# A change to a kernel

A Trainium2 kernel in Tile. Each change is traced through the code before it is run; then its result is given, and at the end why.

## The inputs

From the reference program:

~~~python
D_MODEL = 2048
BATCH = 1
SEQ = 256
DEPTH = 2
HEAD_DIM = 128
ROT_DIM = HEAD_DIM // 4
ROPE_THETA = 500000.0
NORM_EPS = 1e-6
D_FF = 4 * D_MODEL
D_PLE = 256
N_A_LAYERS = DEPTH // 2
N_B_LAYERS = DEPTH - N_A_LAYERS
QBLOCK = 128
NEG_INF = -1e30
FORCE_SCORE = 1e9
TINY = 1e-20
DILATED_GROUPS = ((128, 1), (512, 4), (2048, 16))
HEADS_PER_GROUP_A = D_MODEL // (2 * HEAD_DIM)
NSA_HEADS = D_MODEL // HEAD_DIM
NSA_KV_GROUPS = 4
CMP_LEN = 32
CMP_STRIDE = 16
CMP_HIDDEN = 2 * HEAD_DIM
SLC_LEN = 64
SLC_TOP_N = 16
WIN_LEN = 512
N_NSA_BRANCH = 3
kernel_name = "yoco_dilated_nsa_hybrid"
_drawn_inputs = setup_inputs
def setup_inputs(seed: int = 0) -> dict:
    key = jax.random.key(seed)
    ks = jax.random.split(key, 24)
    f32 = jnp.float32
    def nrm(k, shape, fan_in, scale=1.0):
        return jax.random.normal(k, shape, f32) * (scale * fan_in ** -0.5)
    def gain(k, shape):
        return 1.0 + 0.02 * jax.random.normal(k, shape, f32)
    GA = len(DILATED_GROUPS)
    a_in_cols = 3 * GA * HEADS_PER_GROUP_A * HEAD_DIM
    a_out_rows = HEADS_PER_GROUP_A * HEAD_DIM
    b_q_cols = NSA_HEADS * HEAD_DIM + N_NSA_BRANCH * NSA_HEADS
    kv_cols = 6 * NSA_KV_GROUPS * HEAD_DIM
    return {
        "x": jax.random.normal(ks[0], (BATCH, SEQ, D_MODEL), f32),
        "p": jax.random.normal(ks[1], (DEPTH, BATCH, SEQ, D_PLE), f32),
        "a_w_in": nrm(ks[2], (N_A_LAYERS, D_MODEL, a_in_cols), D_MODEL),
        "a_w_out": nrm(ks[3], (N_A_LAYERS, a_out_rows, D_MODEL), a_out_rows),
        "b_w_qg": nrm(ks[4], (N_B_LAYERS, D_MODEL, b_q_cols), D_MODEL),
        "b_w_out": nrm(ks[5], (N_B_LAYERS, NSA_HEADS * HEAD_DIM, D_MODEL), NSA_HEADS * HEAD_DIM),
        "kv_norm_g": gain(ks[6], (D_MODEL,)),
        "w_kv_shared": nrm(ks[7], (D_MODEL, kv_cols), D_MODEL),
        "cmp_pe_k": 0.1 * jax.random.normal(ks[8], (CMP_LEN, HEAD_DIM), f32),
        "cmp_w1_k": nrm(ks[9], (CMP_LEN * HEAD_DIM, CMP_HIDDEN), CMP_LEN * HEAD_DIM),
        "cmp_w2_k": nrm(ks[10], (CMP_HIDDEN, HEAD_DIM), CMP_HIDDEN, 2.0),
        "cmp_pe_v": 0.1 * jax.random.normal(ks[11], (CMP_LEN, HEAD_DIM), f32),
        "cmp_w1_v": nrm(ks[12], (CMP_LEN * HEAD_DIM, CMP_HIDDEN), CMP_LEN * HEAD_DIM),
        "cmp_w2_v": nrm(ks[13], (CMP_HIDDEN, HEAD_DIM), CMP_HIDDEN, 2.0),
        "attn_norm_g": gain(ks[14], (DEPTH, D_MODEL)),
        "mlp_norm_g": gain(ks[15], (DEPTH, D_MODEL)),
        "mlp_w1": nrm(ks[16], (DEPTH, D_MODEL, D_FF), D_MODEL),
        "mlp_w2": nrm(ks[17], (DEPTH, D_FF, D_MODEL), D_FF, 0.5),
        "ple_norm_g": gain(ks[18], (DEPTH, D_MODEL)),
        "ple_w_gate": nrm(ks[19], (DEPTH, D_MODEL, D_MODEL), D_MODEL),
        "ple_w_proj": nrm(ks[20], (DEPTH, D_PLE, D_MODEL), D_PLE, 0.5),
        "final_norm_g": gain(ks[21], (D_MODEL,)),
    }
def setup_inputs(seed=0):
    import zlib
    import numpy as np
    out = dict(_drawn_inputs(seed))
    spreads = {}
    factors = {'kv_norm_g': 6.148,
     'cmp_pe_k': 4.098,
     'attn_norm_g': 6.448,
     'mlp_norm_g': 3.634,
     'ple_norm_g': 64.0,
     'final_norm_g': 7.596,
     'cmp_pe_v': 8.0}
    for name, (base, spread) in spreads.items():
        noise = np.random.default_rng([zlib.crc32(name.encode()), seed]).standard_normal(out[name].shape)
        drawn = base * np.exp(spread * noise) if base else spread * noise
        out[name] = __import__('jax').numpy.asarray(drawn.astype(out[name].dtype))
    for name, factor in factors.items():
        out[name] = (out[name] * factor).astype(out[name].dtype)
    return out
~~~

## The kernel

This version passes the check below. Parts that the changes do not touch are left out, as marked.

~~~python
import math
from contextlib import ExitStack
import numpy as np
import concourse.bass as bass
import concourse.tile as tile
from concourse import mybir
from concourse._compat import with_exitstack
F32 = mybir.dt.float32
F32R = mybir.dt.float32r
AF = mybir.ActivationFunctionType
ALU = mybir.AluOpType
P = 128
D = 2048
T = 256
KT = D // P
# ... lines 16 to 22 left out
HB = 16
GB = 4
NFB = 4
CH = 1024
ROPE_SWAP = [(j + 16) % 32 for j in range(32)]
WARM_UP = 9
UNIT_AHEAD = (0, 1, 2, 4, 5)
# ... lines 30 to 35 stand in the diff
def halved(ap):
# ... lines 37 to 49 stand in the diff
        got, self.steps = self.steps, kept
        return got
    def advance(self):
        started, self.waiting = self.waiting, []
        going = []
        for g in self.active + started:
            try:
                (self.after if next(g) == "tensor" else going).append(g)
# ... lines 58 to 61 left out
        after, self.after = self.after, []
        for g in after:
            self.begin(g)
    def until(self, cond):
        for _ in range(100):
# ... lines 67 to 70 left out
        raise RuntimeError("a step waits for what no earlier step makes")
    def begin(self, g):
        try:
            next(g)
            self.active.append(g)
        except StopIteration:
            pass
# ... lines 78 to 83 stand in the diff
                g = fn()
                if g is not None:
                    self.begin(g)
                continue
            starting = at < KT // 2
            if starting:
# ... lines 90 to 105 stand in the diff
            self.finish_tensor()
            at += 1
        self.until(lambda: not self.active and not self.waiting)
@with_exitstack
def kernel_body(ctx: ExitStack, tc: tile.TileContext, a: dict, out: bass.AP):
    nc = tc.nc
    ctx.enter_context(tc.manual_schedule())
    prog = Program()
    const = ctx.enter_context(tc.tile_pool(name="const", bufs=1))
    xpool = ctx.enter_context(tc.tile_pool(name="x", bufs=1))
    stat = ctx.enter_context(tc.tile_pool(name="stat", bufs=2))
    tmp = ctx.enter_context(tc.tile_pool(name="tmp", bufs=2))
# ... lines 118 to 120 left out
    pspool = ctx.enter_context(tc.tile_pool(name="ps", bufs=1, space=bass.MemoryType.PSUM))
    cur = {}
    def open_pool(key):
        es = ExitStack()
        cur[key] = es.enter_context(tc.tile_pool(name=key, reuse_waits="tile", bufs=1))
        cur[key + "/es"] = es
    def close_pool(key):
        cur.pop(key)
        cur.pop(key + "/es").close()
    def bank():
        return pspool.tile([P, 512], F32, tag="mm", name="mm", bufs=4)
# ... lines 132 to 139 left out
    def banks2():
        return pspool.tile([P, 2, 512], F32, tag="at", name="at", bufs=2)
# ... lines 142 to 154 left out
    def gain(gi, k):
        return xg0[:, 2 * T + k:2 * T + k + 1] if gi == G_ATTN else gains[:, gi, k:k + 1]
    def load_x(j, order="xTA"):
        nc.sync.dma_start(xp[j], a[order][:, j * 2 * T:(j + 1) * 2 * T])
    def load(n, src):
        t = wpool.tile([P, CH], F32, tag="raw", name="raw", bufs=RAW_BUFS)
        for c in pieces(n) if n == 0 else [slice(0, CH)]:
            nc.sync.dma_start(t[:, c], src[:, c])
        if n < KT // 2 - 1:
            load_x(n + 1)
# ... lines 165 to 180 stand in the diff
                x_a0[1] = early[0]
        return lo
    early = []
    class Norm:
        def __init__(self):
            self.acc, self.n, self.done, self.r, self.col = None, 0, 0, None, None
        def square(self, k, eng=None):
            s = stat.tile([P, T], F32, tag="acc", name="acc") if self.n == 0 else \
                tmp.tile([P, T], F32, tag="sq", name="sq", bufs=3)
# ... lines 190 to 201 left out
        def column(self, parts, ps=None):
# ... lines 203 to 228 left out
        def factor(self, roped=False, rows=False):
# ... lines 230 to 244 left out
            if roped:
                yield
                self.rc = stat.tile([P, T], F32, tag="rc", name="rc", bufs=1)
                self.rs = stat.tile([32, T], F32, tag="rs", name="rs", bufs=1)
# ... lines 249 to 255 left out
    def split_hi(k, gi, eng=None):
# ... lines 257 to 265 left out
    def split_x(k, gi, to, eng=None):
# ... lines 267 to 269 left out
        to[k] = t
    def renorm(k, gi, to, norm):
# ... lines 272 to 274 left out
        split_lo(t, k, gi)
        to[k] = t
        norm.add(s)
    def have(acts, k):
        prog.until(lambda: acts[k] is not None)
        return acts[k]
    def mm_tiles(hi, lo, tiles, run=1):
        for n in range(0, len(tiles), run):
            for ps, col, rhs, first, last in tiles[n:n + run]:
                nc.tensor.matmul(ps, hi[:, col:col + P], rhs, start=first, stop=False)
# ... lines 285 to 293 stand in the diff
    def four_banks():
        parity[0] ^= 1
        if parity[0]:
            return [bank() for _ in range(4)]
        return [p[:, i, :] for p in (banks2(), banks2()) for i in range(2)]
    def delayed(g, n):
        for _ in range(n):
            yield
        yield from g
    def quad(src, nk, acts, done, hooks=None, single_ring=False, late=False, twos=()):
        st = []
        for c in range(nk // 2):
            def step(hi, lo, c=c):
                if c == 0:
                    st.extend([bank() for _ in range(4)] if single_ring else four_banks())
                for i in range(2):
                    have(acts, 2 * c + i)
                mm_tiles(hi, lo, [(st[f], i * 512 + f * P, acts[2 * c + i], 2 * c + i == 0, 2 * c + i == nk - 1)
                                  for f in range(4) for i in range(2)], 2 if c in twos else 1)
                if c < nk // 2 - 1:
                    return []
                return [delayed(done(f, st[f]), f // 2 if late else 0) for f in range(4)]
# ... lines 316 to 318 left out
    def single(src, acts, done, mid=(), ring=bank, twos=()):
        st = []
        for c in range(2):
            def step(hi, lo, c=c):
                if c == 0:
                    st.append(ring())
                tiles = []
                for i in range(8):
                    k = 8 * c + i
                    tiles.append((st[0], i * P, have(acts, k), k == 0, k == KT - 1))
                mm_tiles(hi, lo, tiles, 2 if c in twos else 1)
                return [done(st[0])] if c else []
            prog.chunk(src(c), step)
            if c == 0:
                for fn in mid:
                    prog.op(fn)
    def two_banks(mm):
        if mm:
# ... lines 337 to 342 stand in the diff
            def step(hi, lo, c=c):
                if c == 0:
                    if whole:
                        parity[0] ^= 1
                        st.extend([parity[0], two_banks(parity[0])])
                        st[:] = st[1] + st[:1]
                    else:
                        st.extend(two_banks(ring is bank))
                for i in range(2):
# ... lines 352 to 359 stand in the diff
                        nc.tensor.matmul(st[j], *parts[j][i], start=k == i == 0, stop=k == kt - 1 and i == 2)
                if c < kt // 2 - 1:
                    return []
                return [done(*st)] if whole else [done(j, st[j]) for j in range(2)]
            prog.chunk(src(c), step)
            for fn in (hooks or {}).get(c, ()):
                prog.op(fn)
    def to_head(ps, norm, dst, roped, mark, late=0, lo=None):
        t = sum_halves(ps)
        for _ in range(1 + late):
# ... lines 370 to 406 left out
    def taken_late(f, g, ops=()):
        both = [by_chunk(prog.collect(p)) for p in (f, g)]
        for c in range(0, KT // 2, 2):
            if c == KT // 2 - 2:
                for fn in ops:
                    prog.op(fn)
            for steps in both:
                prog.steps += steps[c] + steps[c + 1]
    def out_proj(src, nk, oT, gi, to, norm, hooks, twos, close):
        def normed(k):
            return renorm(k, gi, to, norm)
        def feature_done(f, ps):
            add_to_x(f, ps)
            yield
            yield from normed(f)
        def new(n):
            return cur["T"].tile([P, D // 2], F32, tag=n, name=n, bufs=1)
        def row_done(q, ps0, ps1, mm):
            y = new("y").rearrange("p (j c) -> p j c", j=2)
# ... lines 426 to 432 stand in the diff
        def chunks(q):
            return lambda c: src[q * (nk // 2) + c]
        quad(chunks(0), nk, oT, feature_done, hooks, True, True, twos)
        prog.op(lambda: parity.__setitem__(0, 1))
        for q in range(1, 4):
            token_major(chunks(q), oT, lambda *ps, q=q: row_done(q, *ps),
                        {2: [close, lambda: open_pool("T")]} if q == 1 else None, whole=True, kt=nk)
# ... lines 440 to 447 stand in the diff
        next(g)
        yield
        yield
        next(g, None)
        yield
        yield
        return w
# ... lines 455 to 459 left out
    def in_pairs(make, q):
        for n in (0, 2):
            gs = [make(4 * q + n + i) for i in range(2)]
            for g in gs:
                next(g)
            yield
            for g in gs:
                next(g, None)
# ... lines 468 to 497 stand in the diff
            if b == 0:
                y[q] = row_tile()
            for j, ps in enumerate((ps0, ps1)):
                if b:
                    nc.vector.tensor_add(y[q][:, j], ps, y[q][:, j])
                else:
                    nc.scalar.copy(y[q][:, j], ps)
# ... lines 505 to 537 stand in the diff
        return cur["h"].tile([P, 2, 512], F32, tag="y", name="y", bufs=4)
    def load_p(layer, to):
        for k in range(2):
            s = cur["h"].tile([P, T], F32, tag="ps", name="ps", bufs=1)
            nc.gpsimd.dma_start(s, a["pT"][layer][:, k * T:(k + 1) * T])
            t = cur["h"].tile([P, 2 * T], F32R, tag="pg", name="pg", bufs=2)
            yield
            yield from split_to(t, s)
            to[k] = t
    def ple(layer, pg, xg, norm, nxt, norm2, last):
# ... lines 548 to 550 left out
        def rows_done(q, ps0, ps1, mm):
            pj[q] = row_tile()
            for j, ps in enumerate((ps0, ps1)):
                nc.scalar.copy(pj[q][:, j], ps)
            return
            yield
        def gate_rows(q, ps0, ps1, mm):
            while norm.col is None:
                yield
            t = cur["j"].tile([P, 2, 512], F32, tag="t", name="t", bufs=1)
            for j, ps in enumerate((ps0, ps1)):
# ... lines 562 to 568 stand in the diff
            yield from in_pairs(squared if last or q < 2 else lambda k: renorm(k, G_KV, nxt, norm2), q)
        def squared(k):
            s = norm2.square(k)
            if last:
                nc.scalar.activation(x[k], x[k], AF.Identity, scale=gains[:, G_FIN, k:k + 1])
# ... lines 574 to 580 left out
        def last_quad(pt):
            kept, ps, xt = [], {}, {}
            halves = [slice(0, T), slice(T, 2 * T)]
            col = {}
            def row(j, k):
                hi, lo = kept[k // 2]
                xk, c = have(xg, k), slice(k % 2 * 512, k % 2 * 512 + 512)
                xh, xl = xk[:, j * P:(j + 1) * P], xk[:, T + j * P:T + (j + 1) * P]
                nc.tensor.matmul(ps[j], xh, hi[:, c], start=k == 0, stop=False)
                nc.tensor.matmul(ps[j], xl, hi[:, c], start=False, stop=False)
                nc.tensor.matmul(ps[j], xh, lo[:, c], start=False, stop=k == KT - 1)
# ... lines 592 to 595 left out
            def sums():
                prog.until(lambda: norm2.done == KT - 4)
                col["ps"] = banks2()
                norm2.column([norm2.acc], col["ps"][:, 1, :])
                for n in ("sv", "sz", "sy", "col"):
                    col[n] = stat.tile([P, 2], F32, tag=n, name=n, bufs=2 if n == "col" else 1)
                both = stat.tile([P, 4], F32, tag="sw", name="sw", bufs=1)
                col["sw"], col["ss"] = both[:, :2], both[:, 2:]
                nc.vector.tensor_scalar(col["sw"], col["ps"][:, 1, :2], 1.0 / D, EPS, op0=ALU.mult, op1=ALU.add)
# ... lines 605 to 616 left out
            def factor(j):
                s, w, v, z, y, r = (col[n][:, j:j + 1] for n in ("ss", "sw", "sv", "sz", "sy", "col"))
                nc.vector.scalar_tensor_tensor(v, s, 1.0 / D, w, op0=ALU.mult, op1=ALU.add)
                nc.vector.tensor_scalar_mul(v, v, 0.5)
                nc.vector.reciprocal(y, z)
                nc.vector.scalar_tensor_tensor(y, y, v, r, op0=ALU.mult, op1=ALU.add)
                nc.vector.reciprocal(r, y)
                return r
            def by_feature(n, rb):
# ... lines 626 to 628 left out
                o, src = outs[q], xp[n].rearrange("p (f t) -> p f t", f=2)[:, :, :P]
# ... lines 630 to 633 left out
            def finish():
# ... lines 635 to 645 left out
                nc.vector.scalar_tensor_tensor(o, xn, r, gain_row["row"], op0=ALU.mult, op1=ALU.mult)
# ... lines 647 to 652 left out
                turned = [turn(1, 0, banks2()[:, 0, :])] + [turn(1, q, bank()) for q in (1, 2)]
# ... lines 654 to 670 left out
                        nc.vector.scalar_tensor_tensor(o, xn, r, gain_row["row"], op0=ALU.mult, op1=ALU.mult)
# ... lines 672 to 675 left out
            for c in range(KT // 2):
                def step(hi, lo, c=c):
                    if c == 0:
                        ps[0], xt[0], ps[1], xt[1] = (bank() for _ in range(4))
                    kept.append((hi, lo))
                    for k in (2 * c, 2 * c + 1):
                        row(0, k)
                    if 0 < c < 4:
                        for k in (2 * c - 2, 2 * c - 1):
                            row(1, k)
                    if c == 5:
                        sums()
                    if c == KT // 2 - 1:
                        finish()
                    return []
                prog.chunk(a["w_gate"][layer * 32 + 24 + c], step)
        def gate_done(k, ps):
# ... lines 693 to 695 left out
            while norm.r is None:
                yield
            nc.vector.tensor_mul(t, t, norm.rb)
# ... lines 699 to 701 left out
            nc.vector.tensor_mul(t, t, pj[k])
            nc.vector.tensor_add(x[k], x[k], t)
            yield
# ... lines 705 to 711 stand in the diff
                pj[4 * q + f] = t
                return
                yield
            if q == 3 and last:
                pt = {}
                def pt_done(j, ps):
                    pt[j] = keep()
                    nc.scalar.copy(pt[j], ps)
# ... lines 720 to 730 left out
            hooks = {4: [lambda: norm.factor(rows=not last)]} if q == 0 else \
                {c: [lambda k=k: split_x(k, G_KV, nxt) for k in (2 * c, 2 * c + 1)] for c in range(4)} if q == 3 else {}
            if q < by_row:
# ... lines 734 to 736 left out
                if q == 1:
                    taken_late(*units)
                elif q:
# ... lines 740 to 742 left out
            quad(gate, KT, xg, lambda f, ps, q=q: gate_done(4 * q + f, ps), hooks)
    n_a0, n_m0, n_p0, n_b1, n_m1, n_p1, n_fin = (Norm() for _ in range(7))
    x_a0, x_m0, x_p0, x_kv, x_a1, x_m1, x_p1 = (new_x() for _ in range(7))
    def start0():
# ... lines 747 to 752 stand in the diff
        cur["mA"] = pa.tile([P, 2, 2 * T], F32, name="mA")
    def tables():
        nc.sync.dma_start(gains, a["gains"])
# ... lines 756 to 768 left out
        s = f32(cur["OA"].tile([P, 2 * T], F32R, tag="oT", name="oT", bufs=HA)) if j else total
# ... lines 770 to 779 left out
    def qk_done(h, i, ps):
# ... lines 781 to 788 left out
        yield from to_head(ps, n_a0, qk[h][:, s * T:(s + 1) * T] if i % 3 else None, True, mark,
                           lo=None if i % 3 else [split[h, i // 3][:, p] for p in range(2)])
    def v_done(u, j, ps):
# ... lines 792 to 797 left out
        v, col = va[u], n_a0.col[:, j:j + 1]
# ... lines 799 to 888 left out
        o = cur["OA"].tile([P, 2 * T], F32R, tag="oT", name="oT", bufs=HA)
# ... lines 890 to 893 left out
    def v_unit(u, hooks=None, ring=bank, first=False):
        token_major(lambda c: a["w_v"][u * 8 + c], x_a0, lambda j, ps: v_done(u, j, ps), hooks, ring, first=first)
    hooks = {c: [lambda k=k: start_x(k) for k in (2 * c + 2, 2 * c + 3)] for c in range(7)}
# ... lines 897 to 899 left out
    for h in range(HA):
# ... lines 901 to 917 left out
        elif u:
            v_unit(u)
    out_proj(a["w_oA"], HA, oT, G_MLP, x_m0, n_m0,
             {0: [lambda: a_pv(HA - 2, True)], 1: [lambda: a_pv(HA - 1, True)]}, (0, 2), lambda: close_pool("A"))
    def plain_rope():
        nc.sync.dma_start(ropeC, a["ropeC"])
# ... lines 924 to 930 stand in the diff
    kvt, zt = {}, {}
    def start1():
        while x_kv[KT - 1] is None or n_b1.r is None:
# ... lines 934 to 939 stand in the diff
            kvt["k", g] = k_tile()
        open_pool("B")
        pb = cur["B"]
# ... lines 943 to 973 left out
    KW = 16 + 2 * T
    def k_tile():
        return cur["O"].tile([P, 2 * KW + 32], F32R, tag="ko", name="ko", bufs=GB)
    def o_tile(h):
        if h == 0:
            return kvt["o0"]
        if h < HB // 2:
            return cur["O"].tile([P, 2 * T], F32R, tag="ob", name="ob", bufs=HB // 2)
        if h >= HB - 4:
            return xap.tile([P, 2 * T], F32R, tag="xa", name="xa")
        g, at = ((0, 0), (0, 2 * T), (1, 2 * T - 64), (2, 2 * T - 128))[h - HB // 2]
# ... lines 985 to 991 left out
    def raw_quad(n, i, hooks=None, twos=()):
        def done(f, ps):
            def mark():
                ready[n] = ready.get(n, 0) + 1
            yield from to_head(ps, n_b1, lambda: zt[n][:, f * T:(f + 1) * T], False, mark, f)
        quad(lambda c: a["w_kv"][i * 8 + c], KT, x_kv, done, hooks, twos=twos)
    def key_unit(n, i, which, at, hooks=None):
        def done(ps0, ps1, mm):
            while "zf" not in zt:
                yield
            w = yield from turned((ps0, ps1), lambda m: zt[at[m]])
            for g in range(GB):
# ... lines 1004 to 1010 stand in the diff
                nc.vector.tensor_mul(k4, src, c4)
                nc.vector.stream_shuffle(sh4, src[:32], ROPE_SWAP)
                nc.vector.tensor_mul(sh4, sh4, s4)
                nc.vector.tensor_add(k4[:32], k4[:32], sh4)
                yield
                t2 = k4.rearrange("p j a r -> p j (a r)")
                nc.scalar.copy(kt_blocks(g, 0, which), t2)
                yield
                nc.vector.tensor_sub(kt_blocks(g, 1, which), t2, f32(kt_blocks(g, 0, which)))
        token_major(lambda c: a["w_kv"][i * 8 + c], x_kv, done, hooks, whole=True)
    def value_unit(n, i, hooks=None):
        def done(j, ps):
            col = n_b1.col[:, j:j + 1]
            if (n, 0) not in kvt:
                value_tiles(n, cur["S"])
            if j:
                nc.scalar.activation(kvt[n, 1], ps, AF.Identity, scale=col)
            else:
                v = kvt[n, 0]
                nc.scalar.activation(v[:, 0], ps, AF.Identity, scale=col)
                yield
                nc.vector.scalar_tensor_tensor(v[:, 1], ps, col, f32(v[:, 0]), op0=ALU.mult, op1=ALU.subtract)
            ready[n, j] = True
        token_major(lambda c: a["w_kv"][i * 8 + c], x_kv, done, hooks, banks2)
    def z_group(n, b):
        prog.until(lambda: ready.get("r" + n) == GB)
        raw, pe, z = zt["r" + n], zt["pe_" + n], zt["z", b % 2]
        zf = zt["zf"][:, b % 2 * 480:(b % 2 + 1) * 480].rearrange("p (g n l) -> p g n l", g=GB, l=8)
        part = list(raw.ap[0])
# ... lines 1040 to 1051 left out
    def compress(n, ring, then):
        st = []
        for c in range(8):
            def step(hi, lo, c=c):
                b = c // 2
                prog.until(lambda: ("z", n, b) in ready)
                z = zt["z", b % 2]
                if c == 0:
                    st.append(ring()[:, :256])
                for i in range(4):
                    zl = z[:, 4 * (c % 2) + i].rearrange("p a g n -> p (a g n)")
                    cols = slice(i * 256, (i + 1) * 256)
                    nc.tensor.matmul(st[0], zl, hi[:, cols], start=c == 0 and i == 0, stop=False)
                    nc.tensor.matmul(st[0], zl, lo[:, cols], start=False, stop=c == 7 and i == 3)
                return [gelu(n, st[0])] if c == 7 else []
            prog.chunk(a["w_c1"][(0 if n == "k" else 8) + c], step)
            if c % 2 == 1:
                m, b = (n, c // 2 + 2) if c < 5 else (then, c // 2 - 2)
# ... lines 1070 to 1076 stand in the diff
            yield
        yield "tensor"
# ... lines 1079 to 1086 stand in the diff
        nc.vector.tensor_mul(t, y, t)
        yield
        nc.scalar.activation(t, t, AF.Tanh, scale=math.sqrt(2.0 / math.pi))
# ... lines 1090 to 1095 left out
        ps = bank()
# ... lines 1097 to 1110 left out
        ps = bank()
# ... lines 1112 to 1126 left out
        ps = bank()
# ... lines 1128 to 1136 left out
        ps = bank()
# ... lines 1138 to 1172 left out
    def gates(hi, lo):
        def go():
# ... lines 1175 to 1196 left out
            for j in range(2):
                nc.scalar.activation(kvt["gs"][:, j], ps[:, j * 64:(j + 1) * 64], AF.Sigmoid,
                                     scale=n_b1.col[:, j:j + 1])
# ... lines 1200 to 1219 left out
    def b_scores(h, ring=bank):
# ... lines 1221 to 1229 left out
        for qp, kp, go, end in ((0, 0, True, False), (1, 0, False, False), (0, 1, False, True)):
            q0, q1 = (q[:, qp * T + j * P:qp * T + (j + 1) * P] for j in range(2))
# ... lines 1232 to 1235 left out
        ps = cur["S"]
        p = ps.tile([P, 3 * T], F32, tag="p", name="p", bufs=2)
        nm = ps.tile([P, 6], F32, tag="nm", name="nm", bufs=3)
        sums = ps.tile([P, 3, 2], F32, tag="sums", name="sums", bufs=3)
# ... lines 1240 to 1243 left out
        parts = ((0, ce[:, :16], first[:, :16], kvt["mc"][:, 0, 0, :]),
# ... lines 1245 to 1249 left out
        for i, dst, src, mask in parts:
# ... lines 1251 to 1254 left out
        for i, dst, src, mask in parts:
# ... lines 1256 to 1279 left out
        for i, src in enumerate((p[:, :P], p[:, T:T + P], p[:, P:T], p[:, 2 * T:2 * T + P],
                                 p[:, T + P:2 * T], p[:, 2 * T + P:], f32(pc))):
# ... lines 1282 to 1294 left out
    pairs = {}
# ... lines 1296 to 1310 left out
    for h in range(HB):
        mid = [lambda h=h: b_pv(h - 4)] if h >= 4 else []
        if h >= 3:
            mid.append(lambda h=h: b_transpose(h - 3))
# ... lines 1315 to 1318 left out
    hooks = {0: [lambda: b_pv(HB - 4, True), lambda: b_transpose(HB - 3)],
             1: [lambda: b_scores(HB - 1, banks2)],
             2: [lambda: b_pv(HB - 3, True), lambda: b_transpose(HB - 2)],
# ... lines 1322 to 1337 stand in the diff
def _feature_major(v):
    k = v.shape[1]
    return v.T.reshape(k // P, P, -1).transpose(1, 0, 2).reshape(P, -1)
def _order():
    return np.arange(T).reshape(T // 4, 2, 2).transpose(1, 0, 2).ravel()
def _tables():
    f = np.float32
    inv = f(500000.0) ** (-np.arange(16, dtype=f) * f(2.0 / 32))
    t = np.arange(T)
# ... lines 1347 to 1352 left out
    order = _order()
# ... lines 1354 to 1361 left out
    halves = [slice(j * P, (j + 1) * P) for j in range(2)]
# ... lines 1363 to 1370 left out
def _layout(i):
# ... lines 1372 to 1374 left out
    a["pT"] = np.stack([_feature_major(i["p"][l, 0]) for l in range(2)])
    gains = [i["attn_norm_g"][0], i["attn_norm_g"][1], i["mlp_norm_g"][0], i["mlp_norm_g"][1],
             i["ple_norm_g"][0], i["ple_norm_g"][1], i["kv_norm_g"], i["final_norm_g"]]
    a["gains"] = np.stack([g.reshape(KT, P).T for g in gains], 1)
    a["xg0"] = np.concatenate([a["xTA"][:, :2 * T], a["gains"][:, G_ATTN]], 1)
    w = i["a_w_in"][0].reshape(D, 3, NGA, HA, DH)
    a["w_qk"] = _singles(w[:, :2].transpose(0, 3, 1, 2, 4).reshape(D, -1))
    v = w[:, 2]
# ... lines 1383 to 1389 stand in the diff
    a["w_proj"] = np.concatenate([_quads(i["ple_w_proj"][l]) for l in range(2)])
    a["w_kv"] = _quads(i["w_kv_shared"])
    qg = i["b_w_qg"][0]
    a["w_q"] = _singles(qg[:, :HB * DH])
    gate = np.concatenate([qg[:, HB * DH:], np.zeros((D, 64 - 3 * HB), np.float32)], 1)
    a["w_g"] = gate.reshape(KT, P, 64).transpose(1, 0, 2).reshape(P, CH)
    a["w_oB"] = _quads(i["b_w_out"][0])
    a["w_c1"] = np.concatenate([i[n].reshape(8, 4, P, 256).transpose(0, 2, 1, 3).reshape(8, P, CH)
# ... lines 1398 to 1419 left out
~~~

## The check

Each version is built for the chip and then run in the instruction-level simulator with its race detector on. The run must end, and the outputs must be finite and agree with the reference within bounds. A version can fail by a data race, a semaphore race, a deadlock, NaN or inf, wrong values, a read of memory that it has not written, or a refusal by the build. The simulator fills memory that was never written with NaN and refuses most reads of bytes that still belong to an earlier tile. Tile gives a tile its slot at its first write; tiles of one tag take their slots in the order in which the code first writes them, while other ready work may be reordered; a deadlock over slots is found when the kernel is built.

## Change 1, to the kernel above

~~~diff
--- before.py
+++ after.py
@@ -30,6 +30,7 @@
 DMA_AHEAD = 7
 SPLIT_AHEAD = 3
 RAW_BUFS, HI_BUFS, LO_BUFS = 4, 6, 5
+MIXED = (2, 5)
 G_ATTN, G_MLP, G_PLE, G_KV, G_FIN = 0, 2, 4, 6, 7
 def f32(ap):
     return ap.bitcast(F32)
@@ -37,13 +38,16 @@
     return ap.rearrange("p (h a s) -> p a h s", h=2, s=2)
 def plain(ap):
     return ap.rearrange("p (a h s) -> p a h s", h=2, s=2)
+class Part:
+    def __init__(self, src=None, make=None, cols=None, held=0):
+        self.src, self.make, self.cols, self.held = src, make, cols, held
 class Program:
     def __init__(self):
         self.steps, self.active, self.waiting, self.after = [], [], [], []
     def op(self, fn):
         self.steps.append((None, fn))
     def chunk(self, src, fn):
-        self.steps.append((src, fn))
+        self.steps.append((src if isinstance(src, Part) else Part(src), fn))
     def collect(self, fn):
         kept, self.steps = self.steps, []
         fn()
@@ -78,6 +82,7 @@
     def run(self, load, copy, sub):
         srcs = [s for s, _ in self.steps if s is not None]
         raw, hi, lo = {}, {}, {}
+        held = []
         loaded = at = copied = subbed = 0
         for src, fn in self.steps:
             if src is None:
@@ -90,16 +95,22 @@
                 self.advance()
             ahead = max(0, min(SPLIT_AHEAD, at - KT // 2 + 2))
             while loaded < len(srcs) and loaded <= at + DMA_AHEAD:
-                if loaded >= RAW_BUFS and loaded - RAW_BUFS >= subbed:
-                    break
-                raw[loaded] = load(loaded, srcs[loaded])
+                if srcs[loaded].make is None:
+                    if len(held) >= RAW_BUFS and held[-RAW_BUFS] >= subbed:
+                        break
+                    raw[loaded] = load(loaded, srcs[loaded].src)
+                    held.append(loaded + srcs[loaded].held)
                 loaded += 1
             while copied < loaded and copied <= at + ahead + (ahead > 0):
-                hi[copied] = copy(copied, raw[copied])
+                if srcs[copied].make is not None:
+                    raw[copied] = srcs[copied].make(raw, copied)
+                hi[copied] = copy(copied, raw[copied], srcs[copied].cols)
                 copied += 1
             while subbed < copied and subbed <= at + ahead:
-                lo[subbed] = sub(subbed, raw.pop(subbed), hi[subbed])
+                lo[subbed] = sub(subbed, raw[subbed], hi[subbed], srcs[subbed].cols)
                 subbed += 1
+            for n in [n for n in raw if n + srcs[n].held < subbed]:
+                del raw[n]
             if not starting:
                 self.advance()
             self.waiting += fn(hi.pop(at), lo.pop(at)) or []
@@ -165,16 +176,16 @@
         return t
     def pieces(n):
         return [slice(0, CH // 2), slice(CH // 2, CH)] if n < 2 else [slice(0, CH)]
-    def copy(n, t):
+    def copy(n, t, cols):
         hi = wpool.tile([P, CH], F32R, tag="hi", name="whi", bufs=HI_BUFS)
-        for i, c in enumerate(pieces(n)):
+        for i, c in enumerate(pieces(n) if cols is None else [cols]):
             nc.scalar.copy(hi[:, c], t[:, c])
             if n == i == 0:
                 early.append(split_hi(1, G_ATTN))
         return hi
-    def sub(n, t, hi):
+    def sub(n, t, hi, cols):
         lo = wpool.tile([P, CH], F32R, tag="lo", name="wlo", bufs=LO_BUFS)
-        for i, c in enumerate(pieces(n)):
+        for i, c in enumerate(pieces(n) if cols is None else [cols]):
             nc.vector.tensor_sub(lo[:, c], t[:, c], f32(hi)[:, c])
             if n == i == 0:
                 split_lo(early[0], 1, G_ATTN)
@@ -285,9 +296,9 @@
             for ps, col, rhs, first, last in tiles[n:n + run]:
                 nc.tensor.matmul(ps[:, :T], lo[:, col:col + P], rhs[:, :T], start=False, stop=last)
     def sum_halves(ps):
-        s = tmp.tile([P, T], F32, tag="es", name="es", bufs=4)
+        s = cur["E"].tile([P, T], F32, tag="es", name="es", bufs=4)
         nc.scalar.copy(s, ps[:, :T])
-        t = tmp.tile([P, T], F32, tag="et", name="et", bufs=7)
+        t = cur["E"].tile([P, T], F32, tag="et", name="et", bufs=7)
         nc.vector.tensor_add(t, ps[:, T:], s)
         return t
     parity = [0]
@@ -337,6 +348,104 @@
             return [bank(), bank()]
         b = banks2()
         return [b[:, 0, :], b[:, 1, :]]
+    def by_token(xg, j):
+        hi, lo = xg if isinstance(xg, tuple) else (xg[:, :T], xg[:, T:])
+        return hi[:, j * P:(j + 1) * P], lo[:, j * P:(j + 1) * P]
+    def terms(xh, xl, wh, wl):
+        return [(xh, wh), (xl, wh), (xh, wl)]
+    def pair_major(src, order, acts, forms, sums, done, hooks=None):
+        c_banks, aux = [None, None], {}
+        touched = {}
+        uses = {"q0": [("c", 0, 0), ("c", 0, 1)], "q1": [("c", 1, 0), ("c", 1, 1)],
+                "a": ["P1", ("c", 1, 0)], "b": [("c", 0, 0)], "t": ["Q5", "Q7"], "u": ["R6", ("c", 0, 1)]}
+        items = [it for o in order for it in
+                 ([(f"q{o[0]}", o[1])] if len(o) == 2 else [(n, o[0]) for n in "abtu"])]
+        last = {}
+        for n, (kind, c) in enumerate(items):
+            for b in uses[kind]:
+                last[b] = n
+        at_end = {j: max(last["c", j, 0], last["c", j, 1]) for j in range(2)}
+        aux_end = max([last[b] for b in ("P1", "Q5", "Q7", "R6") if b in last], default=None)
+        def bank_of(b):
+            if isinstance(b, tuple):
+                if c_banks[b[1]] is None:
+                    c_banks[b[1]] = banks2()
+                return c_banks[b[1]][:, b[2], :]
+            if b not in aux:
+                aux[b] = bank()
+            return aux[b]
+        def product(n, b, w, hi, lo, xh, xl, end=True):
+            wh, wl = hi[:, w * 512:(w + 1) * 512], lo[:, w * 512:(w + 1) * 512]
+            ps = bank_of(b)
+            for i, (x_, w_) in enumerate(terms(xh, xl, wh, wl)):
+                nc.tensor.matmul(ps, x_, w_, start=b not in touched, stop=end and last[b] == n and i == 2)
+                touched[b] = True
+        def step(n, kind, c):
+            def go(hi, lo):
+                if kind[0] == "q":
+                    j = int(kind[1])
+                    for i in range(2):
+                        for h in range(2):
+                            product(n, ("c", j, h), i, hi, lo, *by_token(have(acts, 2 * c + i), h), end=i == 1)
+                else:
+                    f = have(forms, c)
+                    form = lambda i: (f[:, 0, i * P:(i + 1) * P], f[:, 1, i * P:(i + 1) * P])
+                    x1, x2 = acts[2 * c], acts[2 * c + 1]
+                    if kind == "a":
+                        product(n, "P1", 0, hi, lo, *by_token(x1, 0))
+                        product(n, ("c", 1, 0), 1, hi, lo, *form(3))
+                    elif kind == "b":
+                        product(n, ("c", 0, 0), 1, hi, lo, *by_token(x2, 0))
+                    elif kind == "t":
+                        product(n, "Q5", 0, hi, lo, *form(0))
+                        product(n, "Q7", 1, hi, lo, *form(1))
+                    else:
+                        product(n, "R6", 0, hi, lo, *form(2))
+                        product(n, ("c", 0, 1), 1, hi, lo, *by_token(x2, 1))
+                ends = []
+                if n == aux_end:
+                    ends.append(sums(aux))
+                for j in range(2):
+                    if n == at_end[j]:
+                        ends.append(done(j, c_banks[j]))
+                return ends
+            return go
+        def make_t(raw, n):
+            t = cur["z"].tile([P, CH], F32, tag="ts", name="ts", bufs=1)
+            a, b = raw[n - 2], raw[n - 1]
+            halves = lambda v: v.rearrange("p (i n) -> p i n", i=2)
+            nc.vector.tensor_add(halves(t), halves(a), b[:, None, :512].to_broadcast([P, 2, 512]))
+            return t
+        def make_u(raw, n):
+            a, b, t = raw[n - 3], raw[n - 2], raw[n - 1]
+            nc.vector.tensor_add(b[:, :512], t[:, :512], a[:, 512:])
+            nc.vector.tensor_add(b[:, 512:], b[:, :512], b[:, 512:])
+            return b
+        for n, (kind, c) in enumerate(items):
+            part = Part(src(int(kind[1]), c)) if kind[0] == "q" else \
+                {"a": lambda: Part(src(0, c), held=3), "b": lambda: Part(src(1, c), cols=slice(512, CH), held=2),
+                 "t": lambda: Part(make=make_t, held=1), "u": lambda: Part(make=make_u)}[kind]()
+            prog.chunk(part, step(n, kind, c))
+            for fn in (hooks or {}).get(n, ()):
+                prog.op(fn)
+    def x_forms(k, gi, to):
+        u = [tmp.tile([P, T], F32, tag="sq", name="sq", bufs=3) for _ in range(3)]
+        for i in range(2):
+            nc.scalar.activation(u[i], x[k + i], AF.Identity, scale=gain(gi, k + i))
+        yield
+        a, b, s = u
+        nc.vector.tensor_sub(s[:, :P], a[:, P:], b[:, P:])
+        nc.vector.tensor_sub(s[:, P:], a[:, :P], a[:, P:])
+        nc.vector.tensor_sub(a[:, :P], a[:, :P], s[:, :P])
+        nc.vector.tensor_sub(b[:, :P], b[:, :P], a[:, :P])
+        f = cur["z"].tile([P, 2, 2 * T], F32R, tag="xf", name="xf", bufs=2)
+        parts = ((slice(0, T), s), (slice(T, T + P), a[:, :P]), (slice(T + P, 2 * T), b[:, :P]))
+        for c, v in parts:
+            nc.scalar.copy(f[:, 0, c], v)
+        yield
+        for c, v in parts:
+            nc.vector.tensor_sub(f[:, 1, c], v, f32(f[:, 0, c]))
+        to[k // 2] = f
     def token_major(src, acts, done, hooks=None, ring=bank, whole=False, kt=KT, first=False):
         st = []
         for c in range(kt // 2):
@@ -352,8 +461,7 @@
                     k = 2 * c + i
                     xg = have(acts, k)
                     wh, wl = hi[:, i * 512:(i + 1) * 512], lo[:, i * 512:(i + 1) * 512]
-                    parts = [[(xg[:, p + j * P:p + (j + 1) * P], w) for p, w in ((T, wh), (0, wh), (0, wl))]
-                             for j in range(2)]
+                    parts = [terms(*by_token(xg, j), wh, wl) for j in range(2)]
                     order = [(j, i) for i in range(3) for j in range(2)] if first and k < 2 else \
                         [(j, i) for j in range(2) for i in range(3)]
                     for j, i in order:
@@ -426,7 +534,7 @@
             for j, ps in enumerate((ps0, ps1)):
                 nc.scalar.copy(y[:, j], ps)
             yield
-            w = yield from turned(in_halves(y), new)
+            w = yield from turned(y, new)
             add_turned(q, w)
             yield
             yield from in_pairs(normed, q)
@@ -440,8 +548,11 @@
     def turned(src, new):
         z = new("z")
         z5 = z.rearrange("p (b i j r) -> p j i b r", b=4, i=4, j=2)
-        for j in range(2):
-            nc.vector.transpose(z5[:, j], src[j].rearrange("p (i b s) -> p i b s", b=4, s=32))
+        if isinstance(src, (list, tuple)):
+            for j in range(2):
+                nc.vector.transpose(z5[:, j], src[j].rearrange("p (i b s) -> p i b s", b=4, s=32))
+        else:
+            nc.vector.transpose(z5, src.rearrange("p j (i b s) -> p j i b s", b=4, s=32))
         yield
         w = new("w").rearrange("p (a n) -> p a n", a=4)
         g = bounce(z, "dU", w)
@@ -468,30 +579,58 @@
     def mlp(layer, xg, norm, to, norm2, opening):
         y = [None] * 4
         hid = [[None] * 16 for _ in range(NFB)]
+        forms = [None] * (KT // 2)
         def new(n):
-            return cur["z" if n == "t" else "h"].tile([P, D // 2], F32, tag=n, name=n, bufs=1)
+            return cur["h"].tile([P, D // 2], F32, tag=n, name=n, bufs=1)
+        def row():
+            return cur["z"].tile([P, 2, 512], F32, tag="t", name="t", bufs=2)
         def second(n):
-            return new("t") if n == "z" and hid[-1][-1] else flat(row_tile())
-        def up(b, q, ps0, ps1, mm):
+            return flat(row()) if n == "z" and hid[-1][-1] else flat(row_tile())
+        def up(b, q, t):
+            nc.scalar.activation(t, t, AF.Square)
+            yield
+            yield
+            w = yield from turned(t, second if b == 0 and q == 1 else new)
+            w4 = w.rearrange("p a (n i j r) -> p n a (i j) r", n=2, i=2, r=32)
+            for n in range(2):
+                h = cur["z"].tile([P, 2, 2, T], F32R, tag="h", name="h", bufs=8)
+                h5 = h.rearrange("p c i (j a r) -> p c a (i j) r", j=2, r=32)
+                nc.scalar.copy(h5[:, 0], w4[:, n])
+                yield
+                nc.vector.tensor_sub(h5[:, 1], w4[:, n], f32(h5[:, 0]))
+                for i in range(2):
+                    hid[b][4 * q + 2 * n + i] = (h[:, 0, i], h[:, 1, i])
+        def up_plain(b, q, ps0, ps1, mm):
             while norm.col is None:
                 yield
-            t = new("t")
+            t = row()
             for j, ps in enumerate((ps0, ps1)):
-                nc.scalar.activation(t[:, j * 512:(j + 1) * 512], ps, AF.Relu, scale=norm.col[:, j:j + 1])
-            nc.scalar.activation(t, t, AF.Square)
-            yield
-            yield
-            w = yield from turned(in_halves(t.rearrange("p (j c) -> p j c", j=2)), second if b == 0 and q == 1 else new)
-            w4 = w.rearrange("p a (i j r) -> p i j a r", j=2, r=32)
-            for n in (0, 2):
-                hs = [cur["z"].tile([P, 2 * T], F32R, tag="h", name="h", bufs=20)
-                      .rearrange("p (c j a r) -> p c j a r", c=2, j=2, r=32) for _ in range(2)]
-                for i, h3 in enumerate(hs):
-                    nc.scalar.copy(h3[:, 0], w4[:, n + i])
+                nc.scalar.activation(t[:, j], ps, AF.Relu, scale=norm.col[:, j:j + 1])
+            yield from up(b, q, t)
+        def up_mixed(b, q):
+            ts = []
+            def sums(aux):
+                s, o = row(), row()
+                nc.scalar.copy(s[:, 0], aux["P1"])
                 yield
-                for i, h3 in enumerate(hs):
-                    nc.vector.tensor_sub(h3[:, 1], w4[:, n + i], f32(h3[:, 0]))
-                    hid[b][4 * q + n + i] = h3.rearrange("p c j a r -> p (c j a r)")
+                nc.vector.tensor_sub(s[:, 1], aux["R6"], s[:, 0])
+                nc.vector.tensor_add(o[:, 0], aux["Q5"], s[:, 1])
+                nc.vector.tensor_sub(s[:, 1], aux["Q7"], s[:, 1])
+                nc.vector.tensor_sub(o[:, 1], o[:, 0], aux["Q7"])
+                ts.extend((s, o))
+            def done(i, ps):
+                while not ts:
+                    yield
+                t = ts[i]
+                nc.vector.tensor_add(t, ps, t)
+                for j in range(2):
+                    nc.scalar.activation(t[:, j], t[:, j], AF.Relu, scale=norm.col[:, j:j + 1])
+                yield from up(b, q + i, t)
+            plain_ = [c for c in range(KT // 2) if c not in MIXED]
+            c0, c1, c2, c3, c4, c5 = plain_
+            order = [(0, c0), (0, c1), MIXED[:1], (0, c2), (1, c0), (0, c3), MIXED[1:], (0, c4), (0, c5)] + \
+                [(1, c) for c in plain_[1:]]
+            pair_major(lambda i, c: a["w1"][layer * 128 + (b * 4 + q + i) * 8 + c], order, xg, forms, sums, done)
         def normed(k):
             return renorm(k, G_PLE + layer, to, norm2)
         def down(b, q, ps0, ps1, mm):
@@ -505,33 +644,28 @@
             if b < NFB - 1:
                 return
             yield
-            w = yield from turned(in_halves(y[q]), second if q == 1 else new)
+            w = yield from turned(y[q], second if q == 1 else new)
             add_turned(q, w)
             yield
             yield from in_pairs(normed, q)
         def chunks(w, b, q):
             return lambda c: a[w][layer * 128 + (b * 4 + q) * 8 + c]
-        def ups(b, q):
-            token_major(chunks("w1", b, q), xg, lambda *ps: up(b, q, *ps),
-                        {4: [lambda: norm.factor(rows=True)]} if b == q == 0 else None, whole=True)
+        def ups(b, q, hooks=None):
+            token_major(chunks("w1", b, q), xg, lambda *ps: up_plain(b, q, *ps), hooks, whole=True)
         def downs(b, q):
             token_major(chunks("w2", b, q), hid[b], lambda *ps: down(b, q, *ps), whole=True)
-        taken_late(lambda: ups(0, 0), lambda: ups(0, 1), opening)
-        ups(0, 2)
-        ups(0, 3)
-        for b in range(1, NFB):
-            ups(b, 0)
-            for q in range(4):
-                downs(b - 1, q)
-            for q in range(1, 4):
-                ups(b, q)
-        taken_late(lambda: downs(NFB - 1, 0), lambda: downs(NFB - 1, 1))
-        downs(NFB - 1, 2)
-        downs(NFB - 1, 3)
+        taken_late(lambda: ups(0, 0, {4: [lambda: norm.factor(rows=True)]}), lambda: ups(0, 1), opening)
+        for c in MIXED:
+            prog.op(lambda c=c: x_forms(2 * c, G_MLP + layer, forms))
+        for b in range(NFB):
+            for q in range(0, 4, 2):
+                if b or q:
+                    up_mixed(b, q)
+            taken_late(lambda: downs(b, 0), lambda: downs(b, 1))
+            downs(b, 2)
+            downs(b, 3)
         prog.op(lambda: close_pool("z"))
         prog.op(lambda: open_pool("j"))
-    def in_halves(t):
-        return [t[:, j] for j in range(2)]
     def flat(t):
         return t.rearrange("p j c -> p (j c)")
     def row_tile():
@@ -562,7 +696,7 @@
                 nc.scalar.activation(t[:, j], ps, AF.Sigmoid, scale=norm.col[:, j:j + 1])
             yield
             nc.vector.tensor_mul(t, t, pj[q])
-            w = yield from turned(in_halves(t), lambda n: flat(row_tile()) if q == 1 else
+            w = yield from turned(t, lambda n: flat(row_tile()) if q == 1 else
                                   cur["h"].tile([P, D // 2], F32, tag=n, name=n, bufs=1))
             add_turned(q, w)
             yield
@@ -705,7 +839,7 @@
             yield from squared(k)
         for q in range(4):
             def proj_done(f, ps, q=q):
-                s = tmp.tile([P, T], F32, tag="es", name="es", bufs=4)
+                s = cur["E"].tile([P, T], F32, tag="es", name="es", bufs=4)
                 nc.scalar.copy(s, ps[:, :T])
                 t = cur["j"].tile([P, T], F32, tag="pj", name="pj", bufs=8)
                 nc.vector.tensor_add(t, ps[:, T:], s)
@@ -747,6 +881,7 @@
         ps = bank()
         for _ in range(WARM_UP):
             nc.tensor.matmul(ps[:, :P], ones, ones, start=True, stop=True)
+        open_pool("E")
         open_pool("OA")
         open_pool("A")
         pa = cur["A"]
@@ -924,7 +1059,7 @@
         nc.sync.dma_start(ropeS, a["ropeS"])
     prog.op(plain_rope)
     p0, p1 = [None] * 2, [None] * 2
-    opening = [lambda: close_pool("T"), lambda: close_pool("OA"), lambda: open_pool("h"),
+    opening = [lambda: close_pool("T"), lambda: close_pool("OA"), lambda: close_pool("E"), lambda: open_pool("h"),
                lambda: open_pool("z"), lambda: load_p(0, p0)]
     mlp(0, x_m0, n_m0, x_p0, n_p0, opening)
     ple(0, p0, x_p0, n_p0, x_kv, n_b1, False)
@@ -934,6 +1069,7 @@
             yield
         close_pool("j")
         close_pool("h")
+        open_pool("E")
         open_pool("O")
         kvt["o0"] = cur["O"].tile([P, 2 * T], F32R, tag="ob", name="ob", bufs=HB // 2)
         for g in range(GB):
@@ -1004,7 +1140,7 @@
                 while n_b1.r is None:
                     yield
                 k4, c4, s4 = (v.rearrange("p (j a r) -> p j a r", j=2, a=4) for v in
-                              (tmp.tile([P, T], F32, tag="et", name="et", bufs=7), n_b1.rc, n_b1.rs))
+                              (cur["E"].tile([P, T], F32, tag="et", name="et", bufs=7), n_b1.rc, n_b1.rs))
                 src = w.rearrange("p a (g j r) -> p g j a r", j=2, r=32)[:, g]
                 sh = tmp.tile([32, T], F32, tag="rsh", name="rsh", bufs=2)
                 sh4 = sh.rearrange("p (j a r) -> p j a r", j=2, a=4)
@@ -1070,7 +1206,7 @@
                 if m:
                     prog.op(lambda m=m, b=b: z_group(m, b))
     def gelu(n, ps):
-        s = tmp.tile([P, T], F32, tag="et", name="et", bufs=7)
+        s = cur["E"].tile([P, T], F32, tag="et", name="et", bufs=7)
         nc.scalar.copy(s, ps)
         yield
         if n == "k":
@@ -1079,8 +1215,8 @@
         y = bank()[:64, :256]
         nc.tensor.matmul(y, pair, s, start=True, stop=True)
         yield
-        t = tmp.tile([64, T], F32, tag="et", name="et", bufs=7)
-        u = tmp.tile([64, T], F32, tag="et", name="et", bufs=7)
+        t = cur["E"].tile([64, T], F32, tag="et", name="et", bufs=7)
+        u = cur["E"].tile([64, T], F32, tag="et", name="et", bufs=7)
         nc.scalar.activation(t, y, AF.Square)
         yield
         nc.vector.tensor_scalar(t, t, 0.044715, 1.0, op0=ALU.mult, op1=ALU.add)
@@ -1322,16 +1458,24 @@
              4: [lambda: b_pv(HB - 2, True), lambda: b_transpose(HB - 1)],
              5: [lambda: b_pv(HB - 1, True)]}
     out_proj(a["w_oB"], HB, oB, G_MLP + 1, x_m1, n_m1, hooks, (), lambda: (close_pool("S"), close_pool("B")) and None)
-    opening = [lambda: close_pool("T"), lambda: close_pool("O"), lambda: open_pool("h"),
+    opening = [lambda: close_pool("T"), lambda: close_pool("O"), lambda: close_pool("E"), lambda: open_pool("h"),
                lambda: open_pool("z"), lambda: load_p(1, p1)]
     mlp(1, x_m1, n_m1, x_p1, n_p1, opening)
+    prog.op(lambda: open_pool("E"))
     ple(1, p1, x_p1, n_p1, None, n_fin, True)
     prog.run(load, copy, sub)
+    close_pool("E")
     close_pool("j")
     close_pool("h")
 def _quads(w):
     k, n = w.shape
     return w.reshape(k // 256, 2, P, n // 512, 512).transpose(3, 0, 2, 1, 4).reshape(-1, P, CH)
+def _mixed(w, pairs):
+    v = w.reshape(-1, KT // 2, P, 2, 512)
+    for q in pairs:
+        for c in MIXED:
+            v[q:q + 2, c, :, 1] = v[q:q + 2, c, :, 1][::-1].copy()
+    return w
 def _singles(w):
     n = w.shape[1] // P
     return w.reshape(2, 8, P, n, P).transpose(3, 0, 2, 1, 4).reshape(-1, P, CH)
@@ -1383,7 +1527,7 @@
     a["w_v"] = _quads(np.concatenate([t.reshape(D, -1) for h in (0, 4) for t in
                                       (v[:, 0, h:h + 4], v[:, 1:, h:h + 4].transpose(0, 2, 1, 3))], 1))
     a["w_oA"] = _quads(i["a_w_out"][0])
-    a["w1"] = np.concatenate([_quads(i["mlp_w1"][l]) for l in range(2)])
+    a["w1"] = np.concatenate([_mixed(_quads(i["mlp_w1"][l]), range(2, 16, 2)) for l in range(2)])
     a["w2"] = np.concatenate([_quads(i["mlp_w2"][l, b * D:(b + 1) * D]) for l in range(2) for b in range(NFB)])
     a["w_gate"] = np.concatenate([_quads(i["ple_w_gate"][l]) for l in range(2)])
     a["g_last"] = np.broadcast_to(i["final_norm_g"][D - 512:], (P, 512))
~~~

### Trace

1. Hunks in diff order.
- `MIXED = (2, 5)`, class `Part` and `Program.run`: parts with `make`, `cols`, `held`; raw tiles (tag "raw", 4 slots) are kept longer.
- `copy` and `sub`: may convert only `cols`.
- `es` and `et` move from pool `tmp` to a new pool "E", opened and closed around the MLPs.
- `pair_major`: a seven-product scheme over two `banks2()` and four `bank()` tiles.
- `x_forms`: three tiles of tag "sq" (bufs=3) and one "xf" tile (bufs=2).
- `token_major`: same operands through `by_token` and `terms`.
- `turned`: one transpose for a whole tile.
- `mlp`: `row`, `up`, `up_mixed`, new unit order, tag "h" 20 x 2 KiB to 8 x 4 KiB, tag "t" to 2.
- `_mixed`: host swap of weight halves.

2. Do the host layout and the indices agree? `_quads` gives (16, 8, P, 2, 512) per layer. `_mixed` swaps half 1 between quads q and q+1 for q = 2, 4, ..., 14. The mixed units are (b,q) = (0,2), (1,0), ..., (3,2), that is quads 2, 4, ..., 14, while 0 and 1 stay plain. So `src(0,c)` = [W11, W22] and `src(1,c)` = [W12, W21]. They match. Whether the arrays are numpy at that point lies in lines left out.

3. Is the algebra right? `make_t` gives [W11+W12, W22+W12]. `make_u` gives [S, S+W21] with S = W11+W12+W22. The forms are A21-A22, A11-A21, A11-A21+A22 and A12-A11+A21-A22.
- Quad 0, token half 0: P1 + A12·W21 = C11.
- Quad 0, half 1: Q7-R6+P1 = A21·W11 - A22·S; adding A22(S+W21) gives C21.
- Quad 1, half 0: Q5+R6-P1 = A11(W12+W22) - (A21-A22)W22; adding form(3)·W22 gives C12.
- Quad 1, half 1: subtracting Q7 leaves A21·W12 + A22·W22 = C22.
All four hold, so this is no source of wrong values.

4. Do start and stop flags fit the banks? The order expands to 20 items: q0c0, q0c1, a,b,t,u (2 to 5), q0c3, q1c0, q0c4, a,b,t,u (9 to 12), q0c6, q0c7 (14), then five q1 (to 19). `aux_end` = 12, `at_end` = {0: 14, 1: 19}. Each key is its own 2 KiB bank, and `start=b not in touched` is true only for the first matmul there. The PSUM page says that `first_mm` clears the whole bank on the written quadrants; no two groups share a bank here, so nothing is lost. The eight banks are all used, and `sums` at item 12 precedes both `done` calls, which wait on `ts`.

5. Is raw weight data kept long enough? `a` at n has held=3 and is read by `make_u` at n+3. `b` at n+1 has held=2 and is rewritten as u at n+3. `del raw[n]` needs `n + held < subbed`, so u is subbed first. For part `b` only columns 512 onward are converted, and step "b" reads only w=1. No unwritten bytes are read.

6. Are operands legal? `tensor_sub(s[:, 1], aux["R6"], s[:, 0])` has one PSUM input, within the PSUM page's limit of one tensor input for VectorE. `tensor_add(t, ps, t)` likewise. Pool E nests correctly: E, OA, A are closed A, T, OA, E; at the end E, j, h. Whether layer 0's `ple` reaches `proj_done` after E is closed depends on `by_row`, which is left out.

7. Does `x_forms` fit tag "sq"? The caller is
`for c in MIXED: prog.op(lambda c=c: x_forms(2 * c, G_MLP + layer, forms))`,
which places two ops next to each other with no chunk between. In `run`, an op does `g = fn()`, then `self.begin(g)`, then `continue`. `begin` calls `next(g)` once. There is no `advance()` between the two ops.

First op (k=4): `nc.scalar.activation(u[i], ...)` for i = 0, 1 first-writes a and b, then yields. `s` is not written yet.
Second op (k=10): first-writes a' and b', then yields.
The order of first writes in the tag is therefore a, b, a', b', then s, then s'.

8. Slots by hand, with bufs=3 and even with every slot free: a takes slot 0, b slot 1, a' slot 2. b' needs one of a, b, a' released. What releases a? Its readers are `tensor_sub(s[:, :P], a[:, P:], b[:, P:])`, `tensor_sub(s[:, P:], a[:, :P], a[:, P:])`, then the `nc.scalar.copy(f[:, 0, c], v)` with v = `a[:, :P]`. b is read by the first of them and later too. a' waits for the same steps of its own generator. All of these stand after the yield and need s or s'.

9. Could reordering open the ring? s is a tile of the same tag and is first written after b'. So b' waits for a's release, a's release waits for the writes of s, and s waits for its turn behind b'. On ScalarE the copy from a also stands after the activation into b', in a queue that runs in strict order. Delaying b' past s is excluded by the first-write order of one tag. Could an earlier "sq" tile of `Norm.square` provide room? It can only take slots; the total stays 3, and four tiles are live at once.

10. Does a later line rescue it? The next `advance()` comes only at the next chunk, after both begins. `tmp` is one pool with one "sq" ring, and `bufs=3` is given in both places. The cycle is closed in layer 0's MLP already.

11. Remaining places. "t" has two slots for s and o, and both are consumed by their own `up`. "h" has 8 tiles per block, and every `downs(b, ·)` is emitted before the next block's `up_mixed`. "xf" has 2 slots for two forms. In pool z: 4 + 32 + 8 + 8 = 52 KiB against 44 before, with 11 KiB of es/et gone from `tmp` during that phase. Nothing here outranks step 9.

12. Weighing: the arithmetic, banks and raw lifetimes hold. The four live "sq" tiles over three slots form a wait cycle on every schedule, so the forecast is a slot deadlock met at build. The unseen `by_row` and the array type remain lesser doubts.

Verdict before the run: it deadlocks (chance of passing: 5 in 100).

### Result

The version deadlocked.

~~~text
DeadlockException: Deadlock detected!
Tile sq_4990 (needed by I-4993, InstActivation from kernel.py::434) is waiting for a slot of tag 'sq' (without tag= or offset=, a tile's tag is its name) of pool 'tmp' (bufs=3); all of that tag's slots are held by sq_4984, sq_4985, sq_4989.
Tile raw_5078 (needed by I-5079, InstDMACopy from kernel.py::173) is waiting for a slot of tag 'raw' (without tag= or offset=, a tile's tag is its name) of pool 'w' (bufs=4); all of that tag's slots are held by raw_4903, raw_4922, raw_4965, raw_4994.
If the tiles on a line above must be live at the same time, raise bufs= for their tag or give some of them another tag.
  line 1558, in kernel: with _tile.TileContext(nc) as tc:
~~~

## Trying a fix

Steps 7 to 9 found this fault. Tag "sq" of pool "tmp" has bufs=3: sq_4984 and sq_4985 are the first op's a and b, sq_4989 is the second's a', and sq_4990 is b', written ahead of s. Line "raw" only queues behind. The two generators must run one after the other.

~~~diff
--- before.py
+++ after.py
@@ -656,6 +656,8 @@
             token_major(chunks("w2", b, q), hid[b], lambda *ps: down(b, q, *ps), whole=True)
         taken_late(lambda: ups(0, 0, {4: [lambda: norm.factor(rows=True)]}), lambda: ups(0, 1), opening)
-        for c in MIXED:
-            prog.op(lambda c=c: x_forms(2 * c, G_MLP + layer, forms))
+        def all_forms():
+            for c in MIXED:
+                yield from x_forms(2 * c, G_MLP + layer, forms)
+        prog.op(all_forms)
         for b in range(NFB):
             for q in range(0, 4, 2):
~~~

Each call now writes its three "sq" tiles and emits all their readers before the next call writes a', so three slots suffice. `have(forms, c)` advances the single generator until the form exists. No space is added. The remaining risk is a left-out user of "sq" active in between, or a fault hidden so far in the new transpose, the row tiles or the raw lifetimes, since this version never reached the simulator. Chance of passing: 71 in 100.

The patched version passed the check.

The pass confirms the one-generator repair. It was not run on a chip. The patch cures the fault for the check and keeps the rest of the change; it replaces only the two lines that start the forms. It gives up that the second form's activations are issued before the first form is finished. Another place to mend is `bufs=3` of "sq": six slots would hold both calls' tiles, for 3 KiB more per partition, and whether that fits was not tested.

## Why change 1 failed

The deciding rule comes from the check's description: tiles of one tag are first written in code order. A tile of that tag written later in the code therefore cannot pass a blocked one: `s` waits behind b', b' waits for a slot of a, b or a', and none of these is released before `s` or s' is written. Before the change, `x_forms` did not exist, and `square`, the other printed user of "sq", takes at most one tile of the tag per call, so this pair of half-finished calls could not arise.

On a chip. The build stops while the instructions are being ordered, so no program exists and nothing reaches a chip.

The trace in hindsight. Steps 7 to 9 decided it and hold: two adjacent ops, no `advance()` between them, and four `sq` tiles wanted from three slots with `s` still to come. Step 8's list of a's readers is incomplete: the subtractions into `a[:, :P]`, `b[:, :P]` and `f[:, 1, c]` read a too, and they also stand after the yield. Two doubts rested on left-out lines: the array type in step 2 and `by_row` in step 6. The patched version keeps those lines and passes, so neither fails the check. It also keeps the algebra, bank flags and raw lifetimes of steps 3 to 5. That layer 0 already closes the cycle (step 10) follows from the code; the message names no layer.

To carry over. When generators that share a slot ring are started back to back, list the tag's first writes in emitted order up to each `yield`. If the first generator's releases wait for a first write after its `yield`, the next generator must not take a slot which that write needs before it is emitted. Emitting all of the first generator's reads before the next one starts, as the patch does, is enough for this but is not always needed.
